# A change to a kernel

A Trainium2 kernel in Tile. Each change is traced through the code before it is run; then its result is given, and at the end why.

## The inputs

From the reference program:

~~~python
D_MODEL = 1024
BATCH = 1
SEQ = 512
DEPTH = 1
EPS = 1e-6
POOL_WINDOWS = (2, 4, 8, 16)
POOL_GROUPS = 4
POOL_WIDTH = D_MODEL // 2
POOL_GROUP_DIM = POOL_WIDTH // POOL_GROUPS
DN_HEADS = 8
DN_HEAD_DIM = 128
DN_WIDTH = DN_HEADS * DN_HEAD_DIM
CONV_WIDTH = 4
CHUNK = 64
PEER_HEADS = 8
N_KEYS = 128
N_EXPERTS = N_KEYS * N_KEYS
PEER_TOPK = 16
PEER_HALF = 128
PEER_QUERY_DIM = 2 * PEER_HALF
PEER_BLOCK = 64
SPLIT_POINTS = (
    POOL_WIDTH,
    POOL_WIDTH + 3 * DN_WIDTH,
    POOL_WIDTH + 4 * DN_WIDTH,
    POOL_WIDTH + 4 * DN_WIDTH + DN_HEADS,
    POOL_WIDTH + 4 * DN_WIDTH + 2 * DN_HEADS,
    POOL_WIDTH + 4 * DN_WIDTH + 2 * DN_HEADS + D_MODEL,
)
IN_COLS = POOL_WIDTH + 4 * DN_WIDTH + 2 * DN_HEADS + 2 * D_MODEL
SSD_HEADS = 16
SSD_HEAD_DIM = 64
SSD_INNER = SSD_HEADS * SSD_HEAD_DIM
SSD_GROUPS = 2
SSD_STATE = 128
SSD_CONV = 4
SSD_SCAN_CHUNK = CHUNK
CONV_DIM = SSD_INNER + 2 * SSD_GROUPS * SSD_STATE
SB_HEADS = 16
SB_HEAD_DIM = 64
SB_BLOCK = 128
def setup_inputs(seed=0):
    out = dict(first_inputs(seed))
    for name, value in second_inputs(seed + 1).items():
        if name != "x":
            out[name + "_2"] = value
    return out
def setup_inputs(seed=0):
    import zlib
    import numpy as np
    out = dict(_drawn_inputs(seed))
    spreads = {}
    factors = {'b_gate_2': 8.0, 'conv_b_2': 3.309}
    for name, (base, spread) in spreads.items():
        noise = np.random.default_rng([zlib.crc32(name.encode()), seed]).standard_normal(out[name].shape)
        drawn = base * np.exp(spread * noise) if base else spread * noise
        out[name] = __import__('jax').numpy.asarray(drawn.astype(out[name].dtype))
    for name, factor in factors.items():
        out[name] = (out[name] * factor).astype(out[name].dtype)
    return out
~~~

## The kernel

This version passes the check below. Parts that the changes do not touch are left out, as marked.

~~~python
from collections import deque
from contextlib import ExitStack
from itertools import zip_longest
import numpy as np
import concourse.bass as bass
import concourse.tile as tile
from concourse import mybir
F32 = mybir.dt.float32
F32R = mybir.dt.float32r
F16 = mybir.dt.float16
BF = mybir.dt.bfloat16
I32 = mybir.dt.int32
U32 = mybir.dt.uint32
AF = mybir.ActivationFunctionType
OP = mybir.AluOpType
# ... lines 16 to 20 left out
S, D = 512, 1024
# ... lines 22 to 32 left out
class Engine:
    def __init__(self, k, i, eng, per_elem):
        self.k, self.i, self.eng, self.per_elem, self.last = k, i, eng, per_elem, []
    def __getattr__(self, name):
        f = getattr(self.eng, name)
        if name == "dma_start" or not callable(f):
            return f
        def call(*args, **kw):
            k, n, start, outs, chained = self.k, 0, 0.0, [], 0.0
            if not k.counting:
                return f(*args, **kw)
            named = [(i == 0 and "out" not in kw, v) for i, v in enumerate(args)]
            named += [(key in ("out", "accum_out"), v) for key, v in kw.items()]
            for out, ap in named:
                if not hasattr(ap, "dtype"):
                    continue
                n = max(n, int(np.prod(ap.shape[1:])) / (2 if ap.dtype == F16 else 1))
                if ap.name in self.last and not out:
                    chained = 0.125
                by, end = k.ready.get(ap.name, (None, 0.0))
                if by != self.i:
                    start = max(start, end)
                if out:
                    outs.append(ap.name)
            cost = 0.07 + 0.065 * ("accum_out" in kw) + chained + n * self.per_elem
            self.last = outs
            k.done[self.i] = end = max(k.done[self.i], k.t, start) + cost
            for name in outs:
                k.ready[name] = self.i, end + 0.1
            return f(*args, **kw)
        return call
class Core:
    def __init__(self, k, nc):
        self.nc = nc
        self.vector, self.scalar = Engine(k, 0, nc.vector, 0.00106), Engine(k, 1, nc.scalar, 0.0009)
    def __getattr__(self, name):
        return getattr(self.nc, name)
class K:
    def __init__(self, tc, ctx, a, plan=None):
        self.tc, self.ctx, self.a = tc, ctx, a
        self.done, self.ready, self.counting, self.forced = [0.0, 0.0], {}, True, False
        self.nc = Core(self, tc.nc)
        self.n = 0
        self.plan, self.rec, self.late_low = plan, [], None
        self.fetched, self.parts, self.parted, self.cur = {}, {}, set(), 0
        self.t, self.bg, self.nest = 0.0, [], False
        self.pending, self.prep, self.convs = None, [], []
        self.pace, self.pace2, self.gpace = 4.2, 1.0, 4.0
        self.rpace, self.space, self.routed = 3.4, 2.2, 0
        self.l_dve, self.spare = (lambda i: True), None
    def nm(self, s):
        self.n += 1
        return f"{s}_{self.n}"
    def dump(self, name, ap):
        if name in self.a:
            self.nc.sync.dma_start(out=self.a[name], in_=ap)
    def spawn(self, gen, delay=0.0, slack=1.5):
        task = [gen, self.t + delay, slack]
        self.bg.append(task)
        return task
    def when(self, t):
        while self.t < t and not self.forced:
            yield t - self.t
    def dve(self, lat=0.2):
        return self.when(self.done[0] + lat)
    def act(self, lat=0.2):
        return self.when(self.done[1] + lat)
    def step(self, task):
        try:
            d = next(task[0])
        except StopIteration:
            self.bg.remove(task)
            return False
        task[1] = max(task[1], self.t - task[2]) + d
        return True
    def pump(self):
        if self.nest:
            return
        self.nest = True
        for task in list(self.bg):
            while task[1] <= self.t and self.step(task):
                pass
        self.nest = False
    def drain(self, task):
        nested, self.nest = self.nest, True
        forced, self.forced = self.forced, self.forced or nested
        while task in self.bg:
            if task[1] > self.t and not nested:
                self.t = task[1]
                for o in list(self.bg):
                    if o is not task:
                        while o[1] <= self.t and self.step(o):
                            pass
            if task in self.bg:
                self.step(task)
        self.nest, self.forced = nested, forced
# ... lines 129 to 144 left out
    def all(steps):
        for _ in steps:
            pass
    def rsqrt(self, pool, out, v, tag):
        self.all(self.rsqrt_steps(pool, out, v, tag))
# ... lines 150 to 169 left out
    def root_table(self):
        self.nc.scalar.preload_act_table_set("sqrt_and_others")
# ... lines 172 to 207 left out
    def part(self, i):
        if i in self.parted:
            return
        self.parted.add(i)
        if self.plan is not None:
            if i < len(self.plan):
                self.emit_part(i)
            return
        self.done[1] = max(self.done[1], self.t) + 0.07 + 1024 * self.nc.scalar.per_elem
        if self.l_dve(i):
            self.done[0] = max(self.done[0], self.t, self.done[1] + 0.1) + 0.07 + 1024 * self.nc.vector.per_elem
    def emit_part(self, i):
# ... lines 220 to 227 left out
        eng = self.nc.vector if self.l_dve(i) else self.nc.gpsimd
        low = lambda: eng.tensor_tensor(l, raw, h.bitcast(F32), OP.subtract)
        low() if self.late_low is None else self.late_low.append(low)
# ... lines 231 to 234 left out
    def ahead(self, part=True):
        if part:
            self.part(self.cur + 1)
        if self.plan is not None:
            for k in range(self.cur + 2, self.cur + 8):
                self.fetch(k)
    def slab(self, name, *idx):
        i = self.cur
        self.cur += 1
        self.rec.append((name, idx))
        assert self.plan is None or self.plan[i] == (name, idx)
        self.part(i)
# ... lines 247 to 267 left out
    def proj_feat(self, name, idxs, act, consume, bufs=2, mid=None):
# ... lines 269 to 272 left out
        if self.pending:
# ... lines 274 to 279 left out
            for s in range(16 + lag[1]):
                if s == max(lag[1] - 4, 1):
                    hl.append(self.slab(name, first[1]))
                    self.cur -= 1
                if s == 10 and self.spare:
                    self.part(self.cur + 1)
                if s == 8:
                    self.all(self.prep.pop(0))
                if s < 16:
                    feat(s % 8, halves[s // 8])
                for jj in range(2):
# ... lines 291 to 297 left out
                    if k == 15:
                        self.ahead()
                        self.cur += 1 - jj
                        consume(jj, pss[jj])
                if s and self.prep and next(self.prep[0], self) is self:
                    self.prep.pop(0) if s > 8 else None
            while self.prep:
                self.all(self.prep.pop(0))
        for i in idxs:
            h, l = self.slab(name, i)
            kc, w = h.shape[1], h.shape[2]
            for jj in range(w // 128):
                ps = self.pmm.tile([128, 512], F32, name=self.nm("pf"), tag="mm", bufs=bufs)
                sl = slice(jj * 128, jj * 128 + 128)
                self.mm3(ps, [(h[:, c, sl], l[:, c, sl], chunk(ah, c), chunk(al, c)) for c in range(kc)], mid)
# ... lines 313 to 316 left out
    def proj_tok(self, name, i, act, consume, tag=("mm", 2), last=False):
        ah, al = act
        per = 1 if last else 2
# ... lines 320 to 323 left out
        if last:
            order.insert(6, order.pop(3))
        for hf, t in order:
            if hf not in hl:
                hl[hf] = self.slab(name, i, hf)
                if last and hf:
                    self.cur -= 1
            h, l = hl[hf]
            sl = slice(t * 128, t * 128 + 128)
            for c in range(4):
                lh, ll = ah[:, 4 * hf + c, sl], al[:, 4 * hf + c, sl]
# ... lines 335 to 340 left out
            if t == NT - 1:
                self.ahead(not last or hf == 0)
                if last and hf == 0:
                    self.cur += 1
# ... lines 345 to 381 left out
    def consts(self):
# ... lines 383 to 393 left out
        self.big = self.ctx.enter_context(self.tc.tile_pool(name="big", bufs=1))
# ... lines 395 to 423 left out
    def block1_(self):
        nc, a, tc = self.nc, self.a, self.tc
        vec = self.vec
        with ExitStack() as ctx:
# ... lines 428 to 457 left out
            self.root_table()
# ... lines 459 to 465 left out
            self.late_low = []
            self.part(0)
            self.prep = [second, self.more_consts(), narrow_cols()]
            self.all(first)
            for low in self.late_low:
                low()
            self.late_low = None
# ... lines 473 to 507 left out
            self.drain(bg0)
# ... lines 509 to 518 left out
            self.drain(bg1)
# ... lines 520 to 538 left out
            def put_h(i):
                def f(t, ps):
# ... lines 541 to 546 left out
                    if i == 3 and t % 2:
                        pairs = [(hn[:, k, :], h_out[:, k, :]) for k in (t - 1, t)]
                        self.prep = [self.normed(self.mean_eps(ss[:, t - 1:t + 1]), pairs, t == 1)]
                        if t == 1:
                            for _ in range(2):
                                next(self.prep[0])
                    elif i == 3 and t == 2:
                        self.part(self.cur + 1)
                        self.all(self.prep[0])
                return f
            self.root_table()
            for i in range(4):
                self.proj_tok("w_mix_t", i, (mh, ml), put_h(i), tag=(("mm", 2), ("sc", 4))[i % 2], last=(i == 3))
# ... lines 560 to 612 left out
    def conv(self, f, ps, base, nf, out, bias=None):
        nc, vec = self.nc, self.vec
        self.convs = [task for task in self.convs if task in self.bg]
        while len(self.convs) > (1 if len(out.shape) == 2 else 3):
            self.drain(self.convs.pop(0))
# ... lines 618 to 661 left out
            py = self.pmm.tile([128, 512], F32, name=self.nm("py"), tag="tp", bufs=2)
# ... lines 663 to 670 left out
    def pool_up(self, xn, merged, blocks):
        nc, wk = self.nc, self.wk
        yh, yl = self.yhl
        for i in blocks:
# ... lines 675 to 681 left out
            if self.pool_last in self.bg:
                self.drain(self.pool_last)
            wpl = self.slab("w_pool_t", i // 2)
            for k, sgk in ((i - 1, sg0), (i, sg)):
                ps = self.pmm.tile([128, 512], F32, name=self.nm("pf"), tag="mm", bufs=2)
                sl = slice((k % 2) * 128, (k % 2) * 128 + 128)
                self.mm3(ps, [(wpl[0][:, c, sl], wpl[1][:, c, sl], yh[:, c, :], yl[:, c, :]) for c in range(4)])
# ... lines 689 to 702 left out
    def delta_qk(self, gi, g, xn, first, bg):
# ... lines 704 to 719 left out
        def norms():
            while len(tasks) < 2 * HG or not self.forced and any(task in self.bg for task in tasks):
                yield 0.4
            for task in tasks:
                if task in self.bg:
                    self.drain(task)
# ... lines 726 to 767 left out
    def delta_bg(self, gi, g, zs):
# ... lines 769 to 805 left out
        for b in range(4):
            bs = slice(32 * b, 32 * b + 32)
# ... lines 808 to 812 left out
        par = (slice(0, 64), slice(64, 128))
# ... lines 814 to 834 left out
        for b in range(4):
            bs = slice(32 * b, 32 * b + 32)
            nc.sync.dma_start(out=Uu[bs, :, bs], in_=d2[b * NU:(b + 1) * NU].rearrange("u j i -> j u i"))
        yield from self.when(self.t + 4.5)
        for b in range(4):
            bs = slice(32 * b, 32 * b + 32)
# ... lines 841 to 865 left out
        for u8 in range(2):
            us = slice(8 * u8, 8 * u8 + 8)
# ... lines 868 to 873 left out
        for u8 in range(2):
            us = slice(8 * u8, 8 * u8 + 8)
# ... lines 876 to 883 left out
        for u8 in range(2):
            us = slice(8 * u8, 8 * u8 + 8)
# ... lines 886 to 977 left out
    def peer_(self):
# ... lines 979 to 982 left out
        with ExitStack() as ctx:
# ... lines 984 to 992 left out
            wf = big.tile([128, D], F32, name="wf", tag="A")
            nc.sync.dma_start(out=wf, in_=a["brow"][:, B_FFN:B_FFN + D].to_broadcast([128, D]))
# ... lines 995 to 1015 left out
            qs, made, gather = [], [], []
# ... lines 1017 to 1023 left out
            def selects():
                ready = deque()
                for hh in range(H1):
# ... lines 1027 to 1033 left out
                    for t in range(NT):
# ... lines 1035 to 1038 left out
                        if t == 0 and hh % 4 == 3:
                            yield from self.route(0, slice(hh - 3, hh + 1))
                            if hh == 3:
                                gather.append(self.spawn(self.gather(hn), slack=30.0))
                        if t == 2 and len(made) >= 2 * hh + 4 and made[2 * hh + 3] <= self.t:
                            ready.append(scores(hh + 1))
            def put_q(j, ps):
                if j == 0:
                    nc.vector.tensor_tensor(hn[:, 0, :], hn[:, 0, :], wf, OP.mult)
# ... lines 1048 to 1057 left out
            self.l_dve = lambda i: False
            sel = self.spawn(selects())
            self.proj_feat("w_q_t", range(16), (hnh, hnl), put_q)
            def chain():
                while sel in self.bg:
                    yield 1.0
                self.l_dve = lambda i: True
# ... lines 1065 to 1076 left out
            def stage(mid=None):
                nonlocal n0
                st = wk.tile([128, 4, ND], F32, name=self.nm("st"), tag="st", bufs=2)
                for k in range(4):
                    nc.scalar.activation(st[:, k, :], down(n0 + k), AF.Gelu)
                    if mid and k == 1:
                        mid()
                nc.sync.dma_start(out=Ad[n0 // 4], in_=st)
                n0 += 4
            while routing in self.bg and n0 <= NE - 4:
                stage()
            self.drain(routing)
            hraw = [hn[:, 1 + i, :] for i in range(2)]
            self.raws.extend(hraw)
            ar = big.tile([128, 2, 4, ND], F32, name="ar", tag="D")
            gr = big.tile([128, 2, ND // 32, 4, 32], F32, name="gr", tag="H")
            def load_g(dst, ib):
                nc.sync.dma_start(out=dst, in_=Gd[:, :, 4 * ib:4 * ib + 4, :].rearrange("b j i t -> j b i t"))
            def load_s(ib):
                if 4 * ib < n0:
                    nc.sync.dma_start(out=ar[:, ib % 2], in_=Ad[ib])
                    load_g(gr[:, ib % 2], ib)
            def weigh(act, g):
                b4 = lambda t_: t_.rearrange("p n (b t) -> p b n t", t=32)
                w = wk.tile([128, 2, ND], F32, name=self.nm("wr"), tag="pr", bufs=1)
                whl = wk.tile([128, 2, 2, ND], F32R, name=self.nm("whl"), tag="st", bufs=2)
                nc.vector.tensor_tensor(b4(w), b4(act), g, OP.mult)
                nc.scalar.copy(whl[:, 0], w)
                nc.vector.tensor_tensor(whl[:, 1], w, whl[:, 0].bitcast(F32), OP.subtract)
                return [(whl[:, 0, k], whl[:, 1, k]) for k in range(2)]
            self.nup = 0
            def up(*items, then=None):
                hl = [self.slab("up_t", i) for i, _ in items]
                n = len(items)
                for t in range(3):
                    sl = slice(t * 128, t * 128 + 128)
                    for j, (_, (wh, wl)) in enumerate(items):
                        uh, ul = hl[j]
                        for k, (l, r) in enumerate(((wh, uh), (wh, ul), (wl, uh))):
                            for f in range(2):
                                self.mm(ys[t][:, f, :], l[:, sl], r[:, f * 512:(f + 1) * 512],
                                        start=(self.nup == 0 and k == 0), stop=(self.nup + j == NE - 1 and k == 2))
                        self.pump()
                        if t == 2 and j < n - 1:
                            self.part(self.cur + 1)
                    if then:
                        then(t)
                self.nup += n
                if self.nup == NE - 11:
                    self.more = False
                    self.raws = deque(r for r in self.raws if any(r is b for b in self.raw2))
                self.ahead()
                if self.nup == NE - 3:
                    assert not any(r is x for r in self.fetched.values() for x in xraw + hraw)
                    self.wf = xraw[0]
                    nc.sync.dma_start(out=self.wf, in_=a["brow"][:, B_FIN:B_FIN + D].to_broadcast([128, D]))
                    self.l_dve = lambda i: False
            ib = 0
            while n0 < NE or ib < 2:
                load = (lambda: load_s(ib)) if ib < 2 else None
                if n0 < NE:
                    stage(load)
                else:
                    load()
                ib += 1
            ctx2.close()
            py = ctx.enter_context(tc.tile_pool(name="pps2", bufs=1, space=PSUM))
            ys = [py.tile([128, 2, 512], F32, name=f"y{t}") for t in range(1, NT)]
            self.pace = (NE * 18 * 512 / 2400 - self.pace2) / (256 - self.ngather)
            def pair(i):
                r = weigh(ar[:, (i // 4) % 2, i % 4:i % 4 + 2, :], gr[:, (i // 4) % 2, :, i % 4:i % 4 + 2, :])
                if i % 4 == 2:
                    load_s(i // 4 + 2)
                return [(i + k, r[k]) for k in range(2)]
            self.root_table()
            pend = pair(0)
            for i in range(0, NE - 2, 2):
                two, pend = pend, pair(i + 2)
                up(two[0])
                if i == NE - 4:
                    self.spare = [hnh[:, 2 * k:2 * k + 2, :].rearrange("p c t -> p (c t)") for k in range(2)]
                    self.part(self.cur + 2)
                up(two[1])
            self.part(self.cur + 2)
            self.drain(gather[0])
            self.hw = big.tile([128, NT, D], F32, name="hw", tag="D")
            self.xs = big.tile([128, NT, D], F32, name="xs", tag="A")
            self.weigh_tile(0, nc.gpsimd)
            self.square(0, 0)
            def add(t):
                h2 = h[:, t + 1, :].rearrange("p (f d) -> p f d", f=2)
                nc.vector.tensor_tensor(h2, h2, ys[t], OP.add)
                self.weigh_tile(t + 1, nc.gpsimd if t == 2 else nc.vector)
                self.square(0, t + 1)
                if t < 2:
                    self.square(1, t + 1)
                else:
                    self.square(1, 0)
                    self.all(self.norm_pair(1, 2))
                    self.prep = [self.last_norms()]
            up(*pend, then=add)
            self.dump("d_hy", h)
    def top16(self, *rows):
        nc = self.nc
        for src, tmp, vo, io in rows:
            nc.vector.max(out=vo[:, 0:8], in_=src)
        for src, tmp, vo, io in rows:
            nc.vector.max_index(out=io[:, 0:8], in_max=vo[:, 0:8], in_values=src)
        for src, tmp, vo, io in rows:
            nc.vector.match_replace(out=tmp, in_to_replace=vo[:, 0:8], in_values=src, imm_value=-3e38)
        for src, tmp, vo, io in rows:
            nc.vector.max(out=vo[:, 8:16], in_=tmp)
        for src, tmp, vo, io in rows:
            nc.vector.max_index(out=io[:, 8:16], in_max=vo[:, 8:16], in_values=tmp)
    def route(self, t, hs=slice(0, H1)):
        nc, wk = self.nc, self.wk
        W = lambda n, shp, dt=F32, b=1: wk.tile(shp, dt, name=self.nm(n), tag=n, bufs=b)
        nh = hs.stop - hs.start
        v, ix = self.rv[:, t, :, hs], self.rix[:, t, :, hs]
        cand = W("cand", [128, H1, NCAND])[:, hs]
        x, y = v[:, 0], v[:, 1]
        for a0, n, nb in ((0, 1, 16), (1, 2, 8), (3, 2, 4), (5, 3, 2), (8, 8, 1)):
            sh4 = [128, nh, n, nb]
            o = STARTS[a0]
            nc.vector.tensor_tensor(cand[:, :, o:o + n * nb].rearrange("p h (a b) -> p h a b", b=nb),
                                    x[:, :, a0:a0 + n, None].to_broadcast(sh4), y[:, :, None, 0:nb].to_broadcast(sh4), OP.add)
        z = self.ixz[:, hs]
        for f in range(2):
            nc.vector.tensor_copy(z[:, :, f, 1:], ix[:, f, :, :, None].to_broadcast([128, nh, 16, 2]))
        dz = W("dz", [128, H1, 2, 16, 2], F16)[:, hs]
        flat = lambda t_: t_.rearrange("p h f k j -> p (h f) (k j)")
        nc.vector.tensor_tensor(flat(dz), flat(z)[:, :, 2:34], flat(z)[:, :, 0:32], OP.subtract)
        yield from self.dve(-1.0)
        tv = W("tv", [128, H1, 16])[:, hs]
        pos = W("pos", [128, H1, 16], U32)[:, hs]
        ct = W("ct", [128, 2, NCAND])
        for i in range(0, nh, 2):
            self.top16(*((cand[:, j, :], ct[:, j % 2, :], tv[:, j, :], pos[:, j, :]) for j in range(i, min(i + 2, nh))))
            yield from self.dve(-1.0)
        if t or not hs.start:
            self.eidg = [W("i12", [128, 2, 128]), W(f"gate{t == 0}", [128, H1, 16])]
            if t == 0:
                self.eidg[0] = W("eid", [128, 128], U32)
        eid, gate = self.eidg[0], self.eidg[1][:, hs]
        s8 = [128, nh, 16]
        nc.vector.tensor_tensor(gate, tv, tv[:, :, 0:1].to_broadcast(s8), OP.subtract)
# ... lines 1223 to 1233 left out
        for i in range(0, nh, 4):
# ... lines 1235 to 1246 left out
            sl = slice(16 * (hs.start + i), 16 * (hs.start + i + 4))
            nc.vector.tensor_tensor(num[:, :, sl].rearrange("p f (n j) -> p n f j", j=2),
                                    st[:, :, 0:2].rearrange("p (n f) j -> p n f j", f=2),
                                    st[:, :, 2:4].rearrange("p (n f) j -> p n f j", f=2), OP.add)
            if t == 0:
                nc.vector.scalar_tensor_tensor(out=eid[:, sl], in0=num[:, 0, sl], scalar=128.0, in1=num[:, 1, sl],
                                               op0=OP.mult, op1=OP.add)
            if i == 0:
                yield from self.when(ready)
                nc.scalar.activation(gate, gate, AF.Exp)
            yield from self.dve(-1.0)
        gs = W("gs", [128, H1])[:, hs]
        nc.vector.tensor_reduce(out=gs, in_=gate, axis=AX.X, op=OP.add)
        nc.vector.reciprocal(gs, gs)
        nc.vector.tensor_tensor(gate, gate, gs[:, :, None].to_broadcast(s8), OP.mult)
# ... lines 1262 to 1264 left out
    def gates(self, t, Gd):
        nc, wk = self.nc, self.wk
        i12, gate = self.eidg
# ... lines 1268 to 1272 left out
        self.tr(ps[:, 2, :], gate.rearrange("p h k -> p (h k)"), self.ident)
        TI, TG = (W(n, [128, 64, 2, 2], F16) for n in ("TI", "TG"))
        part = lambda t_: t_.rearrange("p k (a b) -> p k a b", b=2)
        nc.scalar.copy(TI.rearrange("p a k b -> p k a b"), part(ps[:, 0:2]))
# ... lines 1277 to 1279 left out
        yield 2.0
        nc.vector.scalar_tensor_tensor(out=lo, in0=g, scalar=GS, in1=hi, op0=OP.mult, op1=OP.subtract)
        def finish(b, s, stg, oh, o1):
            ps = self.ptp.tile([128, 8, 128], F32, name=self.nm("pg8"), tag="gb", bufs=2)
            for q in range(8):
                for k in range(2):
                    self.mm(ps[:, q], oh[:, q // 2, 1, q % 2::2], o1[:, q // 2, k, q % 2::2], start=(k == 0), stop=(k == 1))
            nc.scalar.activation(stg[:, :, 8 * s:8 * s + 8].rearrange("p i t -> p t i"), ps, AF.Copy, scale=1 / GS)
            if s == 3:
                for i in range(0, 128, 32):
                    nc.sync.dma_start(out=Gd[4 * (t - 1) + b][:, i:i + 32], in_=stg[:, i:i + 32])
        shp = [128, 8, 128, 2]
        iota = self.iota2[:, None].to_broadcast(shp)
        for b in range(4):
            stg = self.big.tile([128, 128, 32], F32, name=self.nm("stg"), tag="DH"[b % 2])
            for s in range(4):
                x, begin = 16 * b + 4 * s, self.t
                col = lambda t_: t_[:, x:x + 4].rearrange("p a k b -> p (a k) b")[:, :, None, :].to_broadcast(shp)
                oh = W("oh0", [128, 4, 2, 128], F32, 2).bitcast(F16)
                o1 = W("o12", [128, 4, 2, 128], F32, 2).bitcast(F16)
                flat = lambda t_: t_.rearrange("p a k (i b) -> p (a k) i b", b=2)
                nc.vector.tensor_tensor(flat(oh), iota, col(TI), OP.is_equal)
                nc.vector.tensor_tensor(flat(o1), oh[:, :, 0:1].to_broadcast([128, 4, 2, 256]), col(TG), OP.mult)
                yield from self.dve()
                finish(b, s, stg, oh, o1)
                yield from self.when(begin + self.gpace)
    def gather(self, hn):
        nc, a, wk = self.nc, self.a, self.wk
        eid, gate = self.eid0
        h = self.h
        ru = self.big.tile([128, 4, D], F32, name="ringu", tag="A")
        rv = self.big.tile([128, 4, D], F32, name="ringv", tag="B")
        act = wk.tile([128, 128], F32, name=self.nm("act"), tag="act")
        wgt = wk.tile([128, 128], F32, name=self.nm("wgt"), tag="wgt")
        items = []
        for hh in range(H1 + 1):
            for k in range(16):
                if hh < H1:
                    items.append((0, 16 * hh + k))
                if hh:
                    items.append((1, 16 * (hh - 1) + k))
        done, nf, self.ngather = [0, 0], 0, 0
        def fetch():
            nonlocal nf
            while (nf < len(items) and items[nf][1] < done[items[nf][0]] + 4
                   and items[nf][1] < 16 * self.routed):
                kind, s = items[nf]
                nc.gpsimd.indirect_dma_start(
                    out=(ru, rv)[kind][:, s % 4, :], out_offset=None, in_=a[("down", "up")[kind]],
                    in_offset=bass.IndirectOffsetOnAxis(ap=eid[:, s:s + 1], axis=0))
                nf += 1
        fetch()
        yield 5.0
        for n, (kind, s) in enumerate(items):
            while nf <= n:
                yield 0.5
                fetch()
            if kind == 0:
                nc.vector.scalar_tensor_tensor(out=hn[:, 3, :], in0=ru[:, s % 4, :], scalar=1.0, in1=hn[:, 0, :],
                                               op0=OP.mult, op1=OP.mult, accum_out=act[:, s:s + 1])
                if s % 16 == 15:
                    sl = slice(s - 15, s + 1)
                    nc.scalar.activation(wgt[:, sl], act[:, sl], AF.Gelu)
                    nc.vector.tensor_tensor(wgt[:, sl], wgt[:, sl], gate[:, s // 16, :], OP.mult)
            else:
                nc.vector.scalar_tensor_tensor(out=h[:, 0, :], in0=rv[:, s % 4, :], scalar=wgt[:, s:s + 1],
                                               in1=h[:, 0, :], op0=OP.mult, op1=OP.add)
            yield self.pace
            done[kind] = s + 1
            self.ngather += 1
            fetch()
    def widen(self, gw, g, nh):
        nc = self.nc
        nc.vector.memset(gw, 0.0)
        for k in (0, 32):
            nc.vector.tensor_copy(gw[:, :, k:k + nh], g)
    def decay_rows(self, gr, gw, nh, bufs):
        nc = self.nc
        ps = self.pmm.tile([128, 512], F32, name=self.nm("pgr"), tag="sc", bufs=bufs)
        for n in range(NT):
            self.mm(ps[:, n * 128:n * 128 + 128], gw[:, n, :], self.triu, start=True, stop=True)
        nc.scalar.copy(gr, ps)
        nc.vector.tensor_tensor(gr[32:32 + nh], ps[32:32 + nh], gr[32:32 + nh].bitcast(F32), OP.subtract)
    def decay(self, pd, gr, nh, col, nb, out):
        nc = self.nc
        self.mm(pd, self.identb, self.mnegb[:, None, :].to_broadcast([128, NT, 128]),
                start=True, stop=False, skip_group_check=True)
        self.mm(pd, self.pick[:, col:col + 1].to_broadcast([128, 128]),
                gr.rearrange("p (n i) -> p n i", n=NT), start=False, stop=True, skip_group_check=True)
        for n in range(NT):
            nc.scalar.activation(out[:, n, :], pd[:, n, :], AF.Exp, bias=nb[:, n, col:col + 1])
    def block2(self):
        with self.tc.tile_pool(name="block2sm", bufs=1) as self.sm:
            self.block2_()
    def block2_(self):
        nc, a, tc, sm, big = self.nc, self.a, self.tc, self.sm, self.big
        vec = self.vec
        B8 = lambda n, tag, dt=F32: big.tile([128, 8, 512], dt, name=n, tag=tag)
        TK = lambda n, tag, dt=F32: big.tile([128, NT, D], dt, name=n, tag=tag)
        with ExitStack() as ctx:
            wk = self.wk = ctx.enter_context(tc.tile_pool(name="swk", bufs=1))
            self.pmm = ctx.enter_context(tc.tile_pool(name="sps", bufs=1, space=PSUM))
            ws = wk.tile([128, 8, 16], F32, name="ws2", tag="ws")
            nc.sync.dma_start(out=ws, in_=a["w_dt2"])
            xn = x2h, x2l = B8("x2h", "F", F32R), B8("x2l", "G", F32R)
            self.pending = self.feat(self.xs, x2h, x2l, lambda c: vec[:, V_NPRE + c:V_NPRE + c + 1]), ((1, 2), (0, 3)), 6, ("sc", 2)
            self.x2 = self.h
            self.spawn(self.block_input())
            self.wdt = wk.tile([128, 8, 32], F32R, name="ws2hl", tag="wshl")
            self.bc = wk.tile([128, 4, 512], F32, name="bc", tag="bc")
            self.bt = wk.tile([128, 2, NT, 128], F32, name="bt", tag="bt")
            third = big.tile([128, 2, 1024], F32R, name="third", tag="C")
            self.spare = third[:, 0], third[:, 1]
            zt, yt, vt, og = TK("zt", "A"), TK("yt", "B"), TK("v2t", "H"), B8("og", "D")
            late = None
            def turn(src, dst, copy, silu):
                yield from silu
                pt = self.pmm.tile([128, NT, 128], F32, name=self.nm("ptb"), tag="tp", bufs=2)
                for n in range(NT):
                    self.tr(pt[:, n, :], src[:, n * 128:(n + 1) * 128], self.ident)
                copy(dst, pt)
            def put_bc(j, ps):
                if j == 1:
                    self.split(ws, self.wdt[:, :, 0:16], self.wdt[:, :, 16:32])
                silu = self.conv(8 + j, ps, V_CW2, 12, self.bc[:, j, :], bias=vec[:, V_CB2 + 8 + j:V_CB2 + 9 + j])
                if j < 2:
                    silu = turn(self.bc[:, j, :], self.bt[:, j], nc.scalar.copy, silu)
                self.convs.append(self.spawn(silu))
            self.proj_feat("w_in2_t", range(8, 12), xn, put_bc)
            self.scan_rates(xn)
            xt = TK("xt", "C")
            def put_xs(f, ps):
                nonlocal late
                y = wk.tile([128, 512], F32, name=self.nm("xsf"), tag="cy", bufs=5)
                silu = self.conv(f, ps, V_CW2, 12, y, bias=vec[:, V_CB2 + f:V_CB2 + f + 1])
                late = self.spawn(turn(y, xt[:, :, f * 128:(f + 1) * 128], nc.vector.tensor_copy, silu))
                self.convs.append(late)
            self.proj_feat("w_in2_t", range(0, 8), xn, put_xs)
            scan = self.spawn(self.scan(xt, yt, late))
            for i in range(4):
                self.proj_tok("w_z2_t", i, xn,
                              lambda t, ps, i=i: self.silu2(zt[:, t:t + 2, i * 256:i * 256 + 256], ps),
                              tag=("mm" if i else "sd", 2))
            for i in range(4):
                self.proj_tok("w_v2_t", i, xn,
                              lambda t, ps, i=i: nc.scalar.copy(vt[:, t:t + 2, i * 256:i * 256 + 256], ps))
            yf = {}
            norm = self.spawn(self.scan_norm(scan, yt, zt, yf, B8))
            self.proj_feat("w_in2_t", range(28, 36), xn, lambda j, ps: self.silu2(og[:, j, :], ps))
            sgs = [self.gate2(xn, 36 + i, i) for i in range(4)]
            self.drain(norm)
            merged = B8("merged2", "B")
            for i in range(8):
                if i >= 4:
                    sgs.append(self.gate2(xn, 36 + i, i))
                self.proj_feat("w_ssd_t", [i], yf["hl"], lambda j, ps, i=i:
                               nc.vector.scalar_tensor_tensor(out=merged[:, i, :], in0=sgs[i], scalar=1.0, in1=ps,
                                                              op0=OP.add, op1=OP.mult))
            self.dump("d_m1", merged)
        with ExitStack() as ctx:
            wk = self.wk = ctx.enter_context(tc.tile_pool(name="bwk", bufs=1))
            self.pmm = ctx.enter_context(tc.tile_pool(name="bps", bufs=1, space=PSUM))
            oh, ol = B8("oh2", "C", F32R), B8("ol2", "A", F32R)
            self.trilr = wk.tile([128, 128], F32R, name="trilr")
            nc.vector.scalar_tensor_tensor(out=self.trilr, in0=self.triu, scalar=-1.0, in1=self.ones, op0=OP.add,
# ... lines 1445 to 1448 left out
            nc.scalar.preload_act_table_set("natural_log_exp_and_others")
# ... lines 1450 to 1455 left out
            def qk_slab(f, which, mid):
                def put(j, ps):
# ... lines 1458 to 1460 left out
                    half = (slice(0, 64), slice(64, 128))
# ... lines 1462 to 1524 left out
        with ExitStack() as ctx:
# ... lines 1526 to 1531 left out
            ss = sm.tile([128, NT, 4], F32, name="ss3")
            x2 = self.x2
            self.root_table()
            scales = {}
            def norms(t, n):
                rs = sm.tile([128, n], F32, name=self.nm("rso"), tag=f"rso{n}", bufs=2)
                for k in range(n):
                    scales[t + k] = rs[:, k:k + 1]
                v = self.mean_eps(ss[:, t:t + n])
                yield from self.root_steps(rs, v)
            def finish(t, parts=1):
                w = D // parts
                for k in range(parts):
                    c = slice(k * w, k * w + w)
                    nc.vector.scalar_tensor_tensor(out=out[:, t, c], in0=out[:, t, c], scalar=scales[t], in1=x2[:, t, c],
                                                   op0=OP.mult, op1=OP.add)
                    (nc.scalar if k else nc.sync).dma_start(out=a["out"][t * 128:(t + 1) * 128, c], in_=out[:, t, c])
            def finish_after(t):
                if t == 1:
                    self.all(norms(0, 2))
                    finish(0)
                elif t == 2:
                    self.all(norms(2, 1))
                    finish(1)
                elif t == 3:
                    last = norms(3, 1)
                    next(last)
                    finish(2)
                    self.all(last)
                    finish(3, 2)
            def put_o(i):
                def f(t, ps):
                    sl = slice(i * 256, i * 256 + 256)
                    n = 1 if i == 3 else 2
                    for k in range(n):
                        nc.scalar.activation(junk, ps[:, k, :], AF.Square, accum_out=ss[:, t + k, i:i + 1])
                    nc.vector.tensor_tensor(out[:, t:t + n, sl], ps, wpost[:, None, sl].to_broadcast([128, n, 256]),
                                            OP.mult)
                    if i == 3:
                        finish_after(t)
                return f
            for i in range(4):
                self.proj_tok("w_out_t", i, (mh, ml), put_o(i), tag=(("mm", 2), ("sc", 4))[i % 2], last=(i == 3))
    def weigh_tile(self, t, eng=None):
        (eng or self.nc.vector).tensor_tensor(self.hw[:, t, :], self.h[:, t, :], self.wf, OP.mult)
    def square(self, k, t, vector=False):
        v, acc = (self.h, self.hw)[k][:, t, :], self.ss2[:, k, t:t + 1]
        if vector:
            self.nc.vector.scalar_tensor_tensor(out=self.xs[:, t, :], in0=v, scalar=1.0, in1=v, op0=OP.mult, op1=OP.mult,
                                                accum_out=acc)
        else:
            self.nc.scalar.activation(self.xs[:, t, :], v, AF.Square, accum_out=acc)
    def last_norms(self):
        self.square(1, 3)
        yield
        yield
        yield from self.norm_pair(0, 3)
    def norm_pair(self, t, u):
        nc = self.nc
        ss, v1 = self.ss2[:, :, t:u + 1:u - t], self.v1[:, t:u + 1:u - t]
        v = self.cp.tile([128, 2], F32, name=self.nm("me"), tag="me2", bufs=2)
        nc.vector.tensor_scalar(v1, ss[:, 0], 1.0 / D, EPS, op0=OP.mult, op1=OP.add)
        nc.vector.tensor_scalar(v, ss[:, 1], 1.0 / D, None, op0=OP.mult)
        nc.vector.scalar_tensor_tensor(out=v, in0=v1, scalar=EPS, in1=v, op0=OP.mult, op1=OP.add)
        yield from self.normed(v, [(self.xs[:, k, :], self.hw[:, k, :]) for k in (t, u)], t == 1)
    def block_input(self):
        r1 = self.sm.tile([128, NT], F32, name="r1")
        yield 14.0
        self.rsqrt(self.sm, r1, self.v1, "rt4")
        for t in range(NT):
            self.nc.vector.tensor_scalar(self.h[:, t, :], self.hw[:, t, :], r1[:, t:t + 1], None, op0=OP.mult)
            yield 2.0
    def scan_rates(self, xn):
        nc, a, sm, wk = self.nc, self.a, self.sm, self.wk
        pdt = self.pmm.tile([128, NT, 16], F32, name="pdt", tag="sc", bufs=2)
        narrow = self.narrow(xn, self.wdt, pdt, 2)
        sh = [128, NT, 16]
        T = lambda n, dt=F32: sm.tile(sh, dt, name=n)
        r = self.sr = {n: T(n) for n in ("dt", "ncs", "ecs", "egl", "dtd")}
        def rates():
            yield from narrow
            yield 0.8
            tb = T("tb2")
            rowb = lambda c: self.row[:, None, c:c + 16].to_broadcast(sh)
            nc.vector.tensor_tensor(tb, pdt, rowb(R_DTB2), OP.add)
            self.softplus(sm, r["dt"], tb, "sp2")
            ea = sm.tile([128, 16], F32, name="ea2")
            nc.scalar.activation(ea, self.row[:, R_AL2:R_AL2 + 16], AF.Exp)
            ad = T("ad2")
            nc.vector.scalar_tensor_tensor(out=ad, in0=r["dt"], scalar=-1.0, in1=ea[:, None, :].to_broadcast(sh),
                                           op0=OP.mult, op1=OP.mult)
            gw = wk.tile([128, 512], F32, name="gw2", tag="cy", bufs=5)
            gw = gw.rearrange("p (n h) -> p n h", n=NT)
            self.widen(gw, ad, 16)
            yield from self.dve(0.8)
            r["gr"] = wk.tile([128, 512], F32R, name="gr2", tag="gr2")
            self.decay_rows(r["gr"], gw, 16, 2)
            pg = self.pmm.tile([128, 2, NT * 16], F32, name="pg2", tag="sc", bufs=2)
            self.mm(pg[:, 0, :], self.triu, ad, start=True, stop=True)
            self.mm(pg[:, 1, :], self.ones, ad, start=True, stop=True)
            nc.scalar.activation(r["ncs"], pg[:, 0, :], AF.Copy, scale=-1.0)
            nc.scalar.activation(r["ecs"], pg[:, 0, :], AF.Exp)
            nc.scalar.activation(r["egl"], pg[:, 1, :], AF.Exp)
            nc.vector.tensor_tensor(r["dtd"], pg[:, 1, :], r["ncs"], OP.add)
            nc.scalar.activation(r["dtd"], r["dtd"], AF.Exp)
            nc.vector.scalar_tensor_tensor(out=r["dtd"], in0=r["dtd"], scalar=0.25, in1=r["dt"],
                                           op0=OP.mult, op1=OP.mult)
        self.spawn(rates())
    def scan(self, xt, yt, late):
        while late in self.bg:
# ... lines 1642 to 1645 left out
        for g in range(2):
            pc = self.pmm.tile([128, NT, 128], F32, name=self.nm("pcb"), tag="sc", bufs=2)
            for n in range(NT):
                ns = slice(n * 128, n * 128 + 128)
# ... lines 1650 to 1744 left out
    def stick(self, s_, vt, og, oh, ol):
        nc, wk = self.nc, self.wk
        ds = slice(64 * s_, 64 * s_ + 64)
        seg = [(0, 512), (512, 384), (1024, 256), (896, 128)]
        parts = [slice(0, 512), slice(512, 1280)]
        W = lambda n, dt=F32: wk.tile([128, 1280], dt, name=self.nm(n), tag=n, bufs=1)
        for f in range(8):
# ... lines 1752 to 1758 left out
            for kb in range(NT):
                c, n = seg[kb]
                ks = slice(kb * 128, kb * 128 + 128)
# ... lines 1762 to 1874 left out
def tensors(nc, arrays, outs):
    a = {}
    for name, arr in arrays.items():
        a[name] = nc.dram_tensor(name, arr.shape, mybir.dt.from_np(arr.dtype), kind="ExternalInput").ap()
    for name, shape in outs.items():
        a[name] = nc.dram_tensor(name, shape, F32, kind="ExternalOutput").ap()
# ... lines 1881 to 1893 left out
~~~

## The check

Each version is built for the chip and then run in the instruction-level simulator with its race detector on. The run must end, and the outputs must be finite and agree with the reference within bounds. A version can fail by a data race, a semaphore race, a deadlock, NaN or inf, wrong values, a read of memory that it has not written, or a refusal by the build. The simulator fills memory that was never written with NaN and refuses most reads of bytes that still belong to an earlier tile. Tile gives a tile its slot at its first write; tiles of one tag take their slots in the order in which the code first writes them, while other ready work may be reordered; a deadlock over slots is found when the kernel is built. The race detector takes semaphore waits and drains, with what follows from them, as order. Queue order serves between TensorE's matmuls and transposes, except in the row-tile case below; on another engine it does not order a compute instruction's write after an earlier compute instruction's read, whatever the distance. It also counts as data races, when nothing orders them, two engines on one PSUM bank and 32-partition quadrant, reads included; two matmuls from different row tiles of one tiling mode into one bank and quadrant; and two Pool instructions in which different Q7 cores both read or both write the same 16 partitions, the cores being counted from each operand's start partition. A wait on an engine's compute instruction covers its earlier compute instructions. Most reads of SBUF or PSUM bytes last written under another tensor's name are refused, padding included.

## Change 1, to the kernel above

~~~diff
--- before.py
+++ after.py
@@ -1319,6 +1319,7 @@
                 if hh:
                     items.append((1, 16 * (hh - 1) + k))
         done, nf, self.ngather = [0, 0], 0, 0
+        act_at = last = 0
         def fetch():
             nonlocal nf
             while (nf < len(items) and items[nf][1] < done[items[nf][0]] + 4
@@ -1334,13 +1335,18 @@
             while nf <= n:
                 yield 0.5
                 fetch()
+            if act_at == n or kind == 1 and s % 16 == 0 and act_at > n:
+                act_at = 0
+                sl = slice(16 * last, 16 * last + 16)
+                nc.scalar.activation(wgt[:, sl], act[:, sl], AF.Gelu)
+            if kind == 1 and s % 16 == 0:
+                sl = slice(s, s + 16)
+                nc.vector.tensor_tensor(wgt[:, sl], wgt[:, sl], gate[:, s // 16, :], OP.mult)
+            if kind == 0 and s % 16 == 15:
+                act_at, last = n + 2, s // 16
             if kind == 0:
                 nc.vector.scalar_tensor_tensor(out=hn[:, 3, :], in0=ru[:, s % 4, :], scalar=1.0, in1=hn[:, 0, :],
                                                op0=OP.mult, op1=OP.mult, accum_out=act[:, s:s + 1])
-                if s % 16 == 15:
-                    sl = slice(s - 15, s + 1)
-                    nc.scalar.activation(wgt[:, sl], act[:, sl], AF.Gelu)
-                    nc.vector.tensor_tensor(wgt[:, sl], wgt[:, sl], gate[:, s // 16, :], OP.mult)
             else:
                 nc.vector.scalar_tensor_tensor(out=h[:, 0, :], in0=rv[:, s % 4, :], scalar=wgt[:, s:s + 1],
                                                in1=h[:, 0, :], op0=OP.mult, op1=OP.add)
~~~

### Trace

1. The diff, hunk by hunk.
- Hunk 1 adds `act_at = last = 0` inside `gather`, beside `done, nf, self.ngather`. These are plain Python locals and touch no buffer.
- Hunk 2 puts three blocks ahead of the item's own work. The first is a Gelu on ScalarE over `act[:, sl]` into `wgt[:, sl]`, guarded by `act_at == n or kind == 1 and s % 16 == 0 and act_at > n`. The second is a multiply on VectorE of `wgt[:, sl]` by `gate[:, s // 16, :]`, guarded by `kind == 1 and s % 16 == 0`. The third sets `act_at, last = n + 2, s // 16` where `kind == 0 and s % 16 == 15`.
- Hunk 2 also removes the old block, which did the Gelu and the multiply just after the accumulation of the sixteenth expert.
- No pool, tag, shape or PSUM bank changes. `act` and `wgt` stay [128, 128] F32, one tile each.

2. Scope of the new names. `gather` is a generator, and `act_at` and `last` are assigned in its own body, outside `fetch`. `fetch` declares only `nonlocal nf` and uses neither name. Their values survive each `yield`, so nothing fails in Python here.

3. The item order, by hand. For `hh = 0` the list gets only kind 0, s = 0 to 15, so n = 0 to 15. For `hh = 1` it alternates: (0,16) at n = 16, (1,0) at 17, (0,17) at 18, (1,1) at 19, up to (0,31) at 46 and (1,15) at 47. In general (0,s) with s ≥ 16 sits at n = 16 + 2(s − 16), and (1,s) with s < 112 at n = 17 + 2s. H1 is in left-out lines; `act` has 128 columns and PEER_HEADS is 8, so it is taken as 8. For `hh = 8` only kind 1 is added, s = 112 to 127, at n = 240 to 255.

4. Is the delayed Gelu issued before the multiply for the first head? At n = 15, (0,15), the third block sets `act_at = 17, last = 0`, and then the accumulation writes `act[:, 15:16]`. At n = 16, (0,16), 17 is not 16 and the kind is 0, so nothing fires. At n = 17, (1,0), `act_at == n` holds: the Gelu runs on columns 0 to 15, then the multiply by `gate[:, 0, :]`, then the accumulation into `h[:, 0, :]` with `scalar=wgt[:, 0:1]`. All three are in the needed order, and each crossing between ScalarE and VectorE is a dependency on the `act` or the `wgt` tile, which Tile covers with a semaphore.

5. A middle head. At n = 46, (0,31), `act_at = 48, last = 1`. At n = 48, (0,32), the Gelu runs on columns 16 to 31, all written by then, the last of them at n = 46. At n = 49, (1,16), the second block multiplies columns 16 to 31 by `gate[:, 1, :]`. Columns 0 to 15 of `wgt` had their last reader at n = 47, and the new slice does not overlap them. Heads after this follow the same pattern.

6. The last head. (0,127) is at n = 16 + 2·111 = 238, so `act_at = 240, last = 7`. n = 239 is (1,111), where 111 % 16 = 15, so no block fires. n = 240 is (1,112): the Gelu on 112 to 127 and then the multiply by `gate[:, 7, :]`. The fallback clause with `act_at > n` is never needed on these numbers, and no head is skipped.

7. Does the sentinel collide with a real index? Hunk 1 uses 0 to mean that no Gelu is pending, while `for n, (kind, s) in enumerate(items)` begins at n = 0. On the first trip, item (0,0), once `while nf <= n` has ended, the test is `act_at == n`, that is 0 == 0. It is true, whatever the kind. The body then sets `act_at = 0` and `sl = slice(0, 16)`, since `last` is 0, and issues `nc.scalar.activation(wgt[:, sl], act[:, sl], AF.Gelu)`.

8. Who has written `act[:, 0:16]` by then? `act` is made in `gather` by `wk.tile([128, 128], F32, ..., tag="act")`. The writers of that tile in the printed code are the `accum_out=act[:, s:s + 1]` operands, and the first of them is issued later in this same trip, for s = 0. No memset, copy or DMA into it stands between the tile call and the loop; `fetch` writes only `ru` and `rv`. So the Gelu is the tile's first access, and it is a read. Tile gives a slot at the first write, so at this point the tile has not even been written once.

9. Could a reordering rescue it? The Gelu is traced ahead of the accumulation at s = 0. Tile therefore sees a read followed by a write of the same columns, and orders the write after the read, not the other way. Columns 1 to 15 are written later still, at n = 1 to 15. No legal schedule fills these 16 columns before the read.

10. Does it happen in the built pass? `gather` is spawned from `selects` on `hh == 3` after `route`, and it is drained by `self.drain(gather[0])`, so its loop runs through from n = 0 in the version that is built. If there is also a planning pass, it takes the same branch.

11. What the values would become. If the read were let through, the bytes would be NaN, and `wgt[:, 0:16]` would hold NaN until n = 17. There the Gelu rewrites all 16 columns from real data before any kind 1 item reads them. The final numbers would then be right; the fault is the read itself, not the output. This also means that a wrong-values forecast does not follow from it.

12. The other accesses. `gate[:, s // 16, :]` is read later than before, and fetching is still held by `items[nf][1] < 16 * self.routed`, so the head was routed before its `act` existed. Operands are SBUF F32 on ScalarE and VectorE, with unchanged shapes. On ScalarE, a Gelu moves relative to route's `AF.Exp`; at most that costs a table load. The removed block leaves no hand-written wait behind, as Tile generates them.

13. Weighing. Steps 4 to 6 and 12 show the delay itself to be sound for every real head. Steps 7 to 9 give one fault that is certain on every schedule: at n = 0 the sentinel 0 equals the index, and ScalarE reads 16 columns of `act` that nothing has written. A NaN finding, or a refusal when the kernel is built because the tile has no slot yet, is a possible other face of the same fault. The forecast is that the version fails first by a read of memory that was never written.

Verdict before the run: it reads memory that it has not written, or goes out of bounds (chance of passing: 4 in 100).

### Result

The version read memory that it had not written, or went out of bounds.

~~~text
RuntimeError: Attempt to read data for sbuf tensor act_647_5207 (id: 465) accessed memory that's potentially conflicting with
  - DT_306_2293 (line 781, 
~~~

## Why change 1 failed

Another version passed the same check. Against the failing version (the hunks that bear on the fault; 8 others are left out):

~~~diff
--- before.py
+++ after.py
@@ -1319,7 +1322,6 @@
                 if hh:
                     items.append((1, 16 * (hh - 1) + k))
         done, nf, self.ngather = [0, 0], 0, 0
-        act_at = last = 0
         def fetch():
             nonlocal nf
             while (nf < len(items) and items[nf][1] < done[items[nf][0]] + 4
@@ -1335,18 +1337,13 @@
             while nf <= n:
                 yield 0.5
                 fetch()
-            if act_at == n or kind == 1 and s % 16 == 0 and act_at > n:
-                act_at = 0
-                sl = slice(16 * last, 16 * last + 16)
-                nc.scalar.activation(wgt[:, sl], act[:, sl], AF.Gelu)
-            if kind == 1 and s % 16 == 0:
-                sl = slice(s, s + 16)
-                nc.vector.tensor_tensor(wgt[:, sl], wgt[:, sl], gate[:, s // 16, :], OP.mult)
-            if kind == 0 and s % 16 == 15:
-                act_at, last = n + 2, s // 16
             if kind == 0:
                 nc.vector.scalar_tensor_tensor(out=hn[:, 3, :], in0=ru[:, s % 4, :], scalar=1.0, in1=hn[:, 0, :],
                                                op0=OP.mult, op1=OP.mult, accum_out=act[:, s:s + 1])
+                if s % 16 == 15:
+                    sl = slice(s - 15, s + 1)
+                    nc.scalar.activation(wgt[:, sl], act[:, sl], AF.Gelu)
+                    nc.vector.tensor_tensor(wgt[:, sl], wgt[:, sl], gate[:, s // 16, :], OP.mult)
             else:
                 nc.vector.scalar_tensor_tensor(out=h[:, 0, :], in0=rv[:, s % 4, :], scalar=wgt[:, s:s + 1],
                                                in1=h[:, 0, :], op0=OP.mult, op1=OP.add)
~~~

`act_at = last = 0` uses 0 for "no Gelu pending", but `enumerate(items)` also starts at n = 0. On the first trip, item (0, 0), `act_at == n` is therefore true, and with `last` 0 `sl` is `slice(0, 16)`. The kernel issues `nc.scalar.activation(wgt[:, sl], act[:, sl], AF.Gelu)` before any `accum_out=act[:, s:s + 1]` has written the tile; the first of those follows in the same trip.

The columns of `act` then still carry bytes of an earlier tile. The message names `act_647_5207` and `DT_306_2293`, and the check's rule refuses a read of bytes last written under another tensor's name. The rule comes from the check and the message, not from a skill page.

Two hunks of the repair bear on it: the one that deletes `act_at = last = 0`, and the one that puts the Gelu and the multiply back under `if s % 16 == 15:`, after the sixteenth accumulation. They cure it, since the stray Gelu no longer exists.

On a chip (not run) the stale result lands only in `wgt[:, 0:16]`. The Gelu at n = 17 rewrites those columns from real sums before any kind 1 item reads them, so the code indicates that only the checker objects.

The trace in hindsight. The forecast was right, and by the right cause. Step 7 decided it, with the sentinel equal to the first index, and steps 8 and 9 showed that no write can come before the read. Recounted, the indices hold: (0, 31) at 46, (1, 15) at 47, (0, 127) at 238, (1, 112) at 240.

One step is false. Step 11 says "the bytes would be NaN"; the message shows they belonged to the earlier tile `DT_306_2293`. Step 13's "memory that was never written" is loose in the same way: the tile `act` was unwritten, but its bytes were not.

The result settles step 13's doubt: neither NaN nor a build refusal came first. Step 3 took H1 as 8, its definition being in left-out lines, and the finding does not need it.

To carry over. When an action is deferred to a later loop index held in a variable, compare the variable's idle value with the first index the loop takes. If they are equal, trace what the first trip reads and who has written it.
